# A change to a kernel

A Trainium2 kernel in Tile. Each change is traced through the code before it is run; then its result is given, and at the end why.

## The inputs

From the reference program:

~~~python
D_MODEL = 1024
BATCH = 1
SEQ = 512
DEPTH = 1
DEC_BATCH = 8
DEC_SEQ = 4
PAST_LEN = 1024
PAGE_SIZE = 128
MIX_WIDTH = D_MODEL
HEAD_DIM = 64
RWKV_WIDTH = MIX_WIDTH // 2
RWKV_HEADS = RWKV_WIDTH // HEAD_DIM
ATTN_WIDTH = MIX_WIDTH - RWKV_WIDTH
ATTN_HEADS = ATTN_WIDTH // HEAD_DIM
KV_HEADS = 2
GROUP = ATTN_HEADS // KV_HEADS
DECAY_LORA = 64
AAA_LORA = 64
GATE_LORA = 128
N_RW_COLS = 3 * RWKV_WIDTH + DECAY_LORA + AAA_LORA + GATE_LORA
N_IN_COLS = N_RW_COLS + ATTN_WIDTH + 2 * KV_HEADS * HEAD_DIM
LNX_EPS = 64e-5
WINDOW = 128
ATT_BLOCK = 128
ATTN_SCALE = HEAD_DIM ** -0.5
ROPE_THETA = 500000.0
ROT_DIM = HEAD_DIM // 4
N_META = 16
N_KEYS = 128
N_EXPERTS = N_KEYS * N_KEYS
PEER_HEADS = 8
PEER_TOPK = 16
D_KEY = 256
D_HALF = D_KEY // 2
PEER_BLOCK = 256
NORM_EPS = 1e-5
NEG_INF = -1e30
F32 = jnp.float32
kernel_name = 'hymba_rwkv7_swa_sink_peer_step'
~~~

The reference program's inputs, by name, type and shape:

~~~text
x_prompt: float32 [1, 512, 1024]
x_sample: float32 [8, 4, 1024]
cache_k_win: float32 [1, 8, 128, 2, 64]
cache_v_win: float32 [1, 8, 128, 2, 64]
state_wkv: float32 [1, 8, 8, 64, 64]
state_shift: float32 [1, 8, 1024]
meta_tokens: float32 [16, 1024]
norm1_g: float32 [1, 1024]
w_in: float32 [1, 1024, 2560]
mu_shift: float32 [1, 1792]
w0: float32 [1, 512]
w_lora_w2: float32 [1, 64, 512]
a0: float32 [1, 512]
w_lora_a2: float32 [1, 64, 512]
w_lora_g2: float32 [1, 128, 512]
k_k: float32 [1, 512]
k_a: float32 [1, 512]
r_k: float32 [1, 8, 64]
lnx_w: float32 [1, 512]
lnx_b: float32 [1, 512]
attn_sinks: float32 [1, 8]
w_out: float32 [1, 1024, 1024]
norm2_g: float32 [1, 1024]
w_query: float32 [1, 1024, 2048]
sub_keys: float32 [1, 2, 128, 128]
expert_u: float32 [1, 16384, 1024]
expert_v: float32 [1, 16384, 1024]
final_norm_g: float32 [1024]
~~~

## The kernel

This version passes the check below. Parts that the changes do not touch are left out, as marked.

~~~python
from contextlib import ExitStack
import numpy as np
import concourse.bass as bass
import concourse.tile as tile
from concourse import mybir
from concourse._compat import with_exitstack
F32 = mybir.dt.float32
I32 = mybir.dt.int32
U32 = mybir.dt.uint32
AF = mybir.ActivationFunctionType
OP = mybir.AluOpType
AX = mybir.AxisListType
PSUM = bass.MemoryType.PSUM
D = 1024
# ... lines 15 to 18 left out
HD = 64
NEG = -1e30
DECAY = float(np.exp(-0.5))
SP = 57
NT = 4
GAT = 5
NC = 568
NG = 286
# ... lines 27 to 30 left out
UV = 5
F32R = mybir.dt.float32r
def _constants():
    s = np.arange(128)[:, None]
    t = np.arange(128)[None, :]
    lev = np.stack([((t >> k) & 1 == 1) & ((s >> k) & 1 == 0) & (t >> (k + 1) == s >> (k + 1)) for k in range(6)], 1)
    ak = np.stack([-1.0 * (s < t), 1.0 * (s <= t)], 1)
# ... lines 38 to 47 stand in the diff
    k0 = np.arange(144)[None, :]
    m0 = np.where((q + 16 - k0 >= 0) & (q + 16 - k0 < W), 0.0, NEG)
    b32, s32 = np.arange(32) // 4, np.arange(32) % 4
    cb, cw = np.arange(1024) // 128, np.arange(1024) % 128
    ok = (b32[:, None] == cb[None, :]) & (cw[None, :] >= s32[:, None] + 1)
# ... lines 53 to 63 stand in the diff
    iota16 = np.tile(np.arange(16), (128, 1))
    first = np.tile([0, 16, 32, 40, 48, 52, 56, 60] + list(range(64, 72)), (128, 1))
    hb = (np.arange(128) // 64)
    rks = np.zeros((128, 4, 8))
# ... lines 68 to 80 left out
_CONST, _OFF = _constants()
_MSO = _OFF["ms"][0]
def bc(ap, shape):
    return ap.to_broadcast(shape)
@with_exitstack
def hymba_step(ctx, tc, x_prompt, x_sample, cache_k, cache_v, state_wkv, state_shift, meta, norm1_g, w_in, mu, w0,
# ... lines 87 to 89 left out
    V, A, G, T, DM = nc.vector, nc.scalar, nc.gpsimd, nc.tensor, nc.sync
    uid = [0]
    def _t(pool, tag, bufs, shape, dt=F32):
        uid[0] += 1
        return pool.tile(list(shape), dt, tag=tag, name=f"{tag}_{uid[0]}", bufs=bufs)
    dr = ctx.enter_context(tc.tile_pool(name="dr", bufs=1, space=bass.MemoryType.DRAM))
    mscr = dr.tile([20, 128, NC], F32, name="mscr")
    hscr = dr.tile([NT, 128, D], F32, name="hscr")
    xscr = dr.tile([NT, 128, D], F32, name="xscr")
    hscr_s = dr.tile([32, D], F32, name="hscr_s")
# ... lines 100 to 112 stand in the diff
    def C(name):
        o, shp = _OFF[name]
        n = int(np.prod(shp))
        a = cst[:, o:o + n]
        if len(shp) == 2:
            a = a.rearrange("p (a b) -> p a b", b=shp[1])
        elif len(shp) == 3:
            a = a.rearrange("p (a b c) -> p a b c", b=shp[1], c=shp[2])
        return a
    def transpose(out, in_):
        k = in_.shape[0]
        if in_.shape[1] == 128 and len(in_.shape) == 2:
# ... lines 125 to 151 stand in the diff
        pq = px.enter_context(tc.tile_pool(name="pq", bufs=1, space=PSUM))
        def jps(tag="ps", bufs=8):
            return _t(pq, tag, bufs, [128, 512])
# ... lines 155 to 181 left out
        def put(half, h, rows, pieces):
            p = jps().rearrange("p (a b) -> p a b", a=4)
            for j in range(4):
                k = 4 * half + j
                transpose(p[:, j, 0:rows], h[:rows, k * 128:(k + 1) * 128])
            for c0, n, view in pieces:
                for j in ([None] if n == 128 else range(4)):
                    ks = slice(4 * half, 4 * half + 4) if j is None else 4 * half + j
                    s = p[:, :, c0:c0 + n] if j is None else p[:, j, c0:c0 + n]
                    oH, oL = view(hH[:, ks]), view(hL[:, ks])
                    if j is not None and len(oH.shape) == 3:
                        s = s.rearrange("p (b s) -> p b s", s=oH.shape[2])
                    A.copy(oH, s)
                    V.tensor_tensor(oL, s, oH.bitcast(F32), OP.subtract)
# ... lines 196 to 198 left out
        for half in range(2):
# ... lines 200 to 242 left out
        rksel = cp.tile([128, 4, 8], F32, name="rksel")
# ... lines 244 to 247 left out
        g2s = cp.tile([128, 512], F32, name="g2s")
# ... lines 249 to 252 left out
        DM.dma_start(lnb, lnx_b[0].partition_broadcast(128))
        snk = cp.tile([128, 8], F32, name="snk")
        DM.dma_start(snk, sinks[0].partition_broadcast(128))
        snks = cp.tile([128, 2], F32, name="snks")
# ... lines 257 to 263 stand in the diff
            pv = jps()
            transpose(pv[:, 0:128], skr)
            A.copy(skT[:, c, :], pv[:, 0:128])
        ones = cp.tile([128, 129], F32, name="ones")
        V.memset(ones, 1.0)
        d0s = cp.tile([128, SP], F32, name="d0s")
# ... lines 270 to 277 left out
    def st(tag, bufs, shape, dt=F32):
        return _t(sb, tag, bufs, shape, dt)
    def ax(shape):
        return st("ax", 3, shape)
    def dx(shape):
        return st("dx", 3, shape)
    side, due = [], [0.0]
# ... lines 285 to 291 left out
    def pA():
        beside(RATE)
        return _t(pp, "pA", 1, [128, 512])
    def pB():
        beside(RATE)
        return _t(pp, "pB", 2, [128, 512])
# ... lines 298 to 300 left out
    def pD():
        beside(RATE)
        return _t(pp, "pD", 2, [128, 512])
    def pQ():
        beside(RATE)
        return _t(pp, "pQ", 1, [128, 512])
    def h_transposed(h, rows, put, ps):
        for half in range(2):
            p = ps().rearrange("p (a b) -> p a b", a=4)
            for j in range(4):
                k = 4 * half + j
                transpose(p[:, j, 0:rows], h[:rows, k * 128:(k + 1) * 128])
            put(half, p)
# ... lines 314 to 330 stand in the diff
            T.matmul(pw[:, b, 0:n], lora[0:64, b * 128:(b + 1) * 128], th, start=True, stop=True)
            T.matmul(pz[:, b, 0:n], lora[64:128, b * 128:(b + 1) * 128], m[64:128, 12, :], start=True, stop=True)
        sgt = st("pa", 6, [128, 4, 129])
        sg = sgt.rearrange("p a b -> p (a b)")[:, 0:4 * e].rearrange("p (a b) -> p a b", a=4)
        G.memset(sg[:, :, 0:1], 0.0)
        a = pa()
        for b in range(4):
# ... lines 338 to 349 stand in the diff
        E1 = pa(e)
        A.activation(E1, cs, AF.Exp, scale=-DECAY)
        E2 = cs
        A.activation(E2, cs, AF.Exp, scale=DECAY)
        xr, xk, xv = m[:, 0:4, :], m[:, 4:8, :], m[:, 8:12, :]
# ... lines 355 to 360 left out
        G.tensor_tensor(sq, kk, kk, OP.mult)
        pss = pA()
        T.matmul(pss[:, 0:4 * n], bones, sq.rearrange("p a b -> p (a b)"), start=True, stop=True)
        A.activation(sq.rearrange("p a b -> p (a b)"), pss[:, 0:4 * n], AF.Sqrt)
# ... lines 365 to 394 stand in the diff
        for src, dst in ((AR[:, :, 0, :], None), (bt, Bn), (kt, Kn), (xv, Vn)):
            p = pA()
            for b in range(4):
                transpose(p[:n, b * 128:(b + 1) * 128], src[:, b, :])
            if dst is None:
# ... lines 400 to 427 stand in the diff
                pb_ = pB()[:, 0:4 * n].rearrange("p (a b c) -> p a b c", a=2, b=2)
                pk_ = pB()[:, 0:4 * n].rearrange("p (a b c) -> p a b c", a=2, b=2)
                for bl in range(2):
                    blk = 2 * hg + bl
                    rhs = AR[pb:pb + 64, blk]
                    T.matmul(pb_[:n, bl].rearrange("p a n -> p (a n)"), bt[pb:pb + 64, blk, :], rhs, start=True, stop=True)
                    T.matmul(pk_[:n, bl].rearrange("p a n -> p (a n)"), kt[pb:pb + 64, blk, :], rhs, start=True, stop=True)
                if special:
# ... lines 436 to 453 stand in the diff
            return ml
        def q4():
            return pB()[:, 0:4 * n].rearrange("p (a b) -> p a b", a=4)
        for hg in range(2):
# ... lines 458 to 464 stand in the diff
                pX = q4()
                for q in range(4):
                    transpose(pX[:n, q, :], X[hg][:n, q, :])
# ... lines 468 to 470 left out
            for hg in range(2):
                pP = q4()
                for q in range(4):
                    T.matmul(pP[:n, q, :], mls[hg][:n, q, :], xs[hg][:n, q, :], start=True, stop=True)
                A.copy(xs[hg][:n], pP[:n])
            for hg in range(2):
                pQ = q4()
# ... lines 478 to 484 stand in the diff
                for q in range(4):
                    transpose(pX[:, q, :], X[hg][:, q, :])
# ... lines 487 to 489 left out
            for hg in range(2):
# ... lines 491 to 494 left out
                A.copy(xs[hg][64:128, :, 0:64], pP[64:128, 0:256].rearrange("p (a b) -> p a b", a=4))
            for hg in range(2):
                pQ = pB()
                for q in range(4):
# ... lines 499 to 507 stand in the diff
                for q in range(4):
                    pb = 64 * (q % 2)
                    T.matmul(pW[pb:pb + 64, q // 2, :], RW[:n, 1, 4 * hg + q, :], X[hg][:n, q, :], start=True, stop=True)
                A.copy(W2T[:, 2 * hg:2 * hg + 2, :], pW)
            out.update(W2T=W2T, U=sx[:, 0:512])
        for hg in range(2):
            pW = pB().rearrange("p (a b) -> p a b", a=4)
# ... lines 515 to 520 left out
        for hg in range(2):
# ... lines 522 to 543 left out
        for hg in range(2):
# ... lines 545 to 551 left out
    def gn_out(r, y, ycat):
# ... lines 553 to 556 left out
        mn = small(8, "C")[:n]
        V.tensor_scalar(mn, su, 1.0 / HD, None, OP.mult)
        V.tensor_tensor(y3, y3, bc(mn.unsqueeze(2), [n, 8, 64]), OP.subtract)
        sq = st("gn", 2, [128, 8, 64])[:n]
# ... lines 561 to 567 stand in the diff
        G.tensor_tensor(yf, yf, lnb[:n], OP.add)
        G.tensor_tensor(sq, r["Vn"][:n].rearrange("p (h d) -> p h d", h=8), bc(r["bon"][:n].unsqueeze(2), [n, 8, 64]),
# ... lines 570 to 572 left out
    def wkv_chain(r, l, ycat):
        ends = r["ends"]
        S0 = st("S0", 1, [128, 4, 64])
        V.tensor_tensor(S0, Sst, bc(ends[:, :, 1:2], [128, 4, 64]), OP.mult)
        for hb in range(2):
# ... lines 578 to 587 left out
                     start=True, stop=True)
        Y = st("gn", 2, [128, 512])
# ... lines 590 to 612 stand in the diff
            DM.dma_start(s0i.rearrange("p (h j) -> p h j", h=8), state_wkv[0, b].rearrange("h i j -> i h j"))
            p = pC()
            for blk in range(4):
                transpose(p[:, 64 * blk:64 * blk + 64], s0i[:, 128 * blk:128 * blk + 128])
            for q in range(2):
# ... lines 618 to 624 stand in the diff
        def seqsel(lhsT, pb, blk):
            p = pC()
            T.matmul(p[:n, :], lhsT, s0T[blk][pb:pb + 64, :], start=True, stop=True)
# ... lines 628 to 634 left out
        for h in range(8):
            blk, hb = h // 2, h % 2
# ... lines 637 to 639 left out
        for h in range(8):
            hc = slice(64 * h, 64 * h + 64)
# ... lines 642 to 644 left out
        for h in range(8):
            blk, hb = h // 2, h % 2
# ... lines 647 to 675 left out
    kTA = cp.tile([128, 2, 16 + 512], F32, name="kTA")
    vms = cp.tile([16, 128], F32, name="vms")
    def qkv_nat(qk, rows, ti):
        z = st("qkvn", 2, [128, 832])[:rows]
        p = pC()
        p2 = pC()
        for j in range(4):
            transpose(p[:rows, 128 * j:128 * j + 128], qk[:, j, :])
        for j in range(2):
            transpose(p2[:rows, 128 * j:128 * j + 128], qk[:, 4 + j, :])
        A.copy(z[:, 0:512], p[:rows, :])
        A.copy(z[:, 512:640], p2[:rows, 0:128])
        A.copy(z[:, 704:832], p2[:rows, 128:256])
        x = z[:, 0:640].rearrange("p (h d) -> p h d", d=64)[:, :, 0:16].rearrange("p h (a b) -> p h a b", a=2)
        rp = C("rope")
        co = bc(rp[:rows, ti, 0, :].unsqueeze(1), [rows, 10, 8])
        si = bc(rp[:rows, ti, 1, :].unsqueeze(1), [rows, 10, 8])
        uw = st("rope", 1, [128, 2, 10, 2, 8])[:rows]
        u, w = uw[:, 0], uw[:, 1]
        for a in range(2):
            G.tensor_tensor(u[:, :, a, :], x[:, :, a, :], co, OP.mult)
            G.tensor_tensor(w[:, :, a, :], x[:, :, a, :], si, OP.mult)
        G.tensor_tensor(x[:, :, 0, :], u[:, :, 0, :], w[:, :, 1, :], OP.subtract)
        G.tensor_tensor(x[:, :, 1, :], u[:, :, 1, :], w[:, :, 0, :], OP.add)
        A.copy(z[:, 640:704], z[:, 512:576])
        return z
# ... lines 702 to 721 left out
        qT = st("qT", 1, [128, 4, 128])
        A.copy(qT, pt.rearrange("p (a b) -> p a b", a=4))
        pk = pC()
# ... lines 725 to 770 left out
    def attend_sample(zs, yT):
# ... lines 772 to 776 left out
        for src, dst in ((cache_k, kw_s), (cache_v, vw_s)):
# ... lines 778 to 782 left out
        for half in range(2):
# ... lines 784 to 787 left out
        pk = pC()
# ... lines 789 to 791 left out
        pq_ = pC()
# ... lines 793 to 797 left out
        qT = st("qT", 1, [128, 128])
        A.copy(qT, pq_[:, 0:128])
        mk = dx([128, 1056])
        DM.dma_start(mk, const[:, _MSO:_MSO + 1056])
        for g in range(2):
# ... lines 803 to 826 left out
            PT = st("PT", 2, [32, 128])
# ... lines 828 to 836 left out
    def weights(w, nb):
        wt = st("wst", 2, [128, 8, 128])
        DM.dma_start(wt, w[0][:, nb * 128:(nb + 1) * 128].rearrange("(k p) c -> p k c", p=128))
        return wt
    def top16(src, vals, idx):
        V.max(vals[:, 0:8], src)
        V.max_index(idx[:, 0:8], vals[:, 0:8], src)
# ... lines 844 to 906 stand in the diff
    def halves(rows, nh, tile_):
        return (tile_("vals", [128, 2 * nh, 16])[:rows], tile_("idx", [128, 2 * nh, 16], U32)[:rows])
    def retrieve(vals, idx, rows, nh, dst, tile_):
# ... lines 910 to 914 left out
        cand = tile_("cand", [128, 576])[:rows, 0:72 * nh].rearrange("p (h n) -> p h n", n=72)
        for c0, a0_, na, nb in ((0, 0, 2, 16), (32, 2, 2, 8), (48, 4, 4, 4), (64, 8, 8, 1)):
# ... lines 917 to 919 left out
        top = tile_("top", [128, nh, 16])[:rows]
        sel = tile_("sel", [128, nh, 16], U32)[:rows]
        for h in range(nh):
            top16(cand[:, h, :], top[:, h, :], sel[:, h, :])
        def sm(dt=F32):
            return tile_("sm", [128, nh, 16], dt)[:rows]
# ... lines 926 to 938 left out
        d1 = tile_("d1", [128, nh, 16])[:rows]
        G.tensor_copy(d1[:, :, 0:1], i4[:, :, 0, 0:1])
        G.tensor_tensor(d1[:, :, 1:16], i4[:, :, 0, 1:16], i4[:, :, 0, 0:15], OP.subtract)
        res = dst[0:2] if len(dst) == 3 else [tile_("res", [128, 128])[:, 0:n] for _ in range(2)]
        for h in range(nh):
            for c, eng, tab, pos, op, val in ((0, V, first, pf, OP.is_le, d1), (1, G, iota16, bf, OP.is_equal, i4[:, :, 1, :])):
                eq = tile_("eq", [128, 16, 16])[:rows]
# ... lines 946 to 959 left out
    def experts(h2, ei, gate, nk, acc, fresh):
# ... lines 961 to 973 left out
        def dot(k, u):
            V.tensor_tensor_reduce(out=u, in0=u, in1=h2, scale=1.0, scalar=0.0, op0=OP.mult, op1=OP.add,
                                   accum_out=pre[:, k:k + 1])
# ... lines 977 to 987 left out
    def finish(x2, y, rows, dst, gf, kind="F"):
        rms(x2[:rows], y[:rows], rows, gf, kind)
        DM.dma_start(dst, y[:rows])
# ... lines 991 to 1000 stand in the diff
            G.dma_start(h2S[32 * kg:32 * kg + 32, :], hscr_s)
        box = []
        def mk():
            box.append(px2())
            return box[0]
        yield from experts(h2S, plS[0], plS[1], 32, mk, True)
        xs2 = ph2()
        G.dma_start(xs2[0:32, :], xscr_s)
        for kg in range(4):
            part = box[0]
            if kg:
                part = gat()
                G.dma_start(part[0:32, :], box[0][32 * kg:32 * kg + 32, :])
            V.tensor_tensor(xs2[0:32, :], xs2[0:32, :], part[0:32, :], OP.add)
        finish(xs2, gat(), 32, y_s.rearrange("b s d -> (b s) d"), final_g(gat()))
    def tile_experts(i, ei, ga):
        h2 = ph2()
        G.dma_start(h2, hscr[i])
        box = []
        def mk():
            x2 = px2()
            G.dma_start(x2, xscr[i])
            box.append(x2)
            return x2
        yield from experts(h2, ei, ga, 128, mk, False)
        finish(box[0], gat(), 128, y_p[0, 128 * i:128 * i + 128, :], final_g(gat()))
    def load_qk(c0, n):
        qk = st("qk6", 1, [128, 6, 128])[:, :, 0:n]
# ... lines 1029 to 1051 stand in the diff
        if i == 3:
            DM.dma_start(kw_p[0, 0].rearrange("w g d -> w (g d)"), z[:, 512:640])
            DM.dma_start(vw_p[0, 0].rearrange("w g d -> w (g d)"), z[:, 704:832])
        attend_prompt(i, z, zs.get(i - 1), ycats[i])
    def rest(i):
        yT = dx([128, 8, 128])
# ... lines 1058 to 1107 stand in the diff
    wp = st("gn", 2, [64, 512])
# ... lines 1109 to 1114 stand in the diff
    dp = ctx.enter_context(tc.tile_pool(name="dp", bufs=1, space=PSUM))
    def dt_(tag, bufs, shape, dt=F32):
        return _t(dn, tag, bufs, shape, dt)
# ... lines 1118 to 1122 left out
    for c, dst in enumerate((i1T, i2T, gaT)):
# ... lines 1124 to 1132 left out
        for half in range(2):
# ... lines 1134 to 1171 left out
        for half in range(2):
# ... lines 1173 to 1209 left out
    room = dict(vals=[(0, 0)], idx=[(0, 256)], top=[(0, 512)], sel=[(0, 640)], d1=[(0, 768)], res=[(0, 896), (0, 1024)],
                eq=[(0, 1152), (0, 1408)], sm=[(0, 1664), (0, 1792), (0, 1920), (1, 1024), (1, 1152)],
                cand=[(1, 1280)], sc=[(1, 0), (1, 512)])
    turn = {}
    def late_tile(kind, shape, dt=F32):
# ... lines 1215 to 1219 left out
    top = halves(128, 8, late_tile)
    for g in range(4):
        sc = late_tile("sc", [128, 4, 128])
# ... lines 1223 to 1252 left out
        x2, y = xy[:, 0], xy[:, 1]
        DM.dma_start(x2, xscr[2 + i])
        for half in range(2):
# ... lines 1256 to 1268 left out
def kernel(**inputs):
# ... lines 1270 to 1273 left out
    for name in _INS:
        a = np.ascontiguousarray(inputs[name])
        arrays[f"in_{name}_dram"] = a
        args.append(nc.dram_tensor(f"in_{name}_dram", a.shape, mybir.dt.from_np(a.dtype), kind="ExternalInput").ap())
    arrays["in_const_dram"] = _CONST
    args.append(nc.dram_tensor("in_const_dram", _CONST.shape, F32, kind="ExternalInput").ap())
    for i, shape in enumerate(_OUTS):
        args.append(nc.dram_tensor(f"out_{i}_dram", shape, F32, kind="ExternalOutput").ap())
# ... lines 1282 to 1285 left out
~~~

## The check

Each version is built for the chip and then run in the instruction-level simulator with its race detector on. The run must end, and the outputs must be finite and agree with the reference within bounds. A version can fail by a data race, a semaphore race, a deadlock, NaN or inf, wrong values, a read of memory that it has not written, or a refusal by the build. The simulator fills memory that was never written with NaN and refuses most reads of bytes that still belong to an earlier tile. Tile gives a tile its slot at its first write; tiles of one tag take their slots in the order in which the code first writes them, while other ready work may be reordered; a deadlock over slots is found when the kernel is built.

## Change 1, to the kernel above

~~~diff
--- before.py
+++ after.py
@@ -38,10 +38,9 @@
     seq = np.full(128, -1)
     for b in range(NB):
         seq[5 * b:5 * b + 4] = b
-    seq[40:56] = 8
     same = (seq[:, None] == seq[None, :]) & (seq[:, None] >= 0)
-    spm = np.stack([-1.0 * (same & (s < t)), 1.0 * (same & (s <= t))], 1)[:, :, :56]
-    sel = (seq[:, None] == np.arange(9)[None, :]).astype(np.float32)
+    spm = np.stack([-1.0 * (same & (s < t)), 1.0 * (same & (s <= t))], 1)[:, :, :40]
+    sel = (seq[:, None] == np.arange(8)[None, :]).astype(np.float32)
     q = np.arange(128)[:, None]
     kk = np.arange(256)[None, :]
     m1 = np.where((q + 128 - kk >= 0) & (q + 128 - kk < W), 0.0, NEG)
@@ -53,11 +52,11 @@
     nk = (b32[:, None] == b32[None, :]) & (s32[None, :] <= s32[:, None])
     ms = np.where(np.concatenate([ok, nk], 1), 0.0, NEG)
     ms = np.tile(ms, (4, 1))
-    pos = np.zeros((128, 5))
+    pos = np.zeros((128, 6))
     for i in range(4):
         pos[:, i] = NM + 128 * i + np.arange(128)
     pos[:32, 4] = 1024 + s32
-    pos[32:48, 4] = np.arange(16)
+    pos[:16, 5] = np.arange(16)
     inv = (np.float32(500000.0) ** (-np.arange(0, 16, 2, dtype=np.float32) / np.float32(16))).astype(np.float32)
     ang = pos.astype(np.float32)[:, :, None] * inv
     rope = np.stack([np.cos(ang), np.sin(ang)], 2).astype(np.float32)
@@ -100,13 +99,21 @@
     xscr_s = dr.tile([32, D], F32, name="xscr_s")
     sscr = dr.tile([32, 16, 128], F32, name="sscr")
     s1scr = dr.tile([128, 16, 128], F32, name="s1scr")
+    yscr = dr.tile([NT - 1, 128, D], F32, name="yscr")
+    yscr_s = dr.tile([128, 8, 32], F32, name="yscr_s")
     p0 = ctx.enter_context(tc.tile_pool(name="p0", bufs=1))
-    fr = ctx.enter_context(ExitStack())
+    kx = ctx.enter_context(ExitStack())
+    kp = kx.enter_context(tc.tile_pool(name="kp", bufs=1))
+    fr = kx.enter_context(ExitStack())
     cp = fr.enter_context(tc.tile_pool(name="cp", bufs=1))
     def small(n, kind, dt=F32):
         return _t(p0, "s" + kind, 4 if kind in "ABR" else 9, [128, 8], dt)[:, 0:n]
     def gat(shape=(128, D)):
         return _t(p0, "gat", GAT, shape)
+    def px2():
+        return _t(p0, "x2", 1, [128, D])
+    def ph2():
+        return _t(p0, "h2", 1, [128, D])
     ident = p0.tile([128, 128], F32, name="ident")
     DM.dma_start(ident, const[:, _OFF["ident"][0]:_OFF["ident"][0] + 128])
     cst = cp.tile([128, _MSO], F32, name="cst")
@@ -125,27 +132,18 @@
             T.transpose(out, in_, ident[:k, :k])
         else:
             T.matmul(out, in_, ident[:k, :k], start=True, stop=True)
+    epsn, epsg = (p0.tile([128, 1], F32, name=f"eps{i}") for i in range(2))
+    V.memset(epsn, 1e-5)
+    V.memset(epsg, 64e-5)
     def rsqrt(x, n, rows, mul, eps, kind):
-        v = small(n, kind)[:rows]
-        V.tensor_scalar(v, x, mul, eps, OP.mult, OP.add)
-        ti = small(n, kind, I32)[:rows]
-        V.tensor_scalar(ti, v.bitcast(I32), 1, None, OP.logical_shift_right)
-        yi = small(n, kind, I32)[:rows]
-        V.tensor_scalar(yi, ti, -1, 0x5F3759DF, OP.mult, OP.add)
-        y = yi.bitcast(F32)
-        for _ in range(3):
-            a = small(n, kind)[:rows]
-            V.tensor_tensor(a, y, y, OP.mult)
-            b = small(n, kind)[:rows]
-            V.scalar_tensor_tensor(b, a, -0.5, v, OP.mult, OP.mult)
-            y2 = small(n, kind)[:rows]
-            V.scalar_tensor_tensor(y2, b, 1.5, y, OP.add, OP.mult)
-            y = y2
+        y = small(n, kind)[:rows]
+        A.activation(y, x, AF.Sqrt, scale=mul, bias=eps[:rows])
+        V.reciprocal(y, y)
         return y
     def rms(x, out, rows, g, kind="D", junk=None):
         ss = small(1, kind)[:rows]
         A.activation(out if junk is None else junk, x, AF.Square, accum_out=ss)
-        r = rsqrt(ss, 1, rows, 1.0 / D, 1e-5, kind)
+        r = rsqrt(ss, 1, rows, 1.0 / D, epsn, kind)
         V.scalar_tensor_tensor(out, x, r, g[:rows], OP.mult, OP.mult)
     with ExitStack() as px:
         pj = px.enter_context(tc.tile_pool(name="pj", bufs=1))
@@ -257,7 +255,7 @@
         for hl in range(4):
             DM.dma_start(snks[32 * hl:32 * hl + 32, :],
                          sinks[0].rearrange("(g h) -> h g", g=2)[hl].partition_broadcast(32))
-        skT = cp.tile([128, 2, 128], F32, name="skT")
+        skT = kp.tile([128, 2, 128], F32, name="skT")
         for c in range(2):
             skr = _t(pj, "skr", 2, [128, 128])
             DM.dma_start(skr, sub_keys[0, c])
@@ -314,17 +312,19 @@
     Sst = cp.tile([128, 4, 64], F32, name="Sst")
     Sbd = cp.tile([128, 4, 2, 64], F32, name="Sbd")
     V.memset(Sbd, 0.0)
-    def rwkv_prep(c0, special):
-        n = 56 if special else 128
+    def rwkv_prep(c0, n):
+        special, meta_ = n == 40, n == 16
         e = n + 1
-        m = st("m14", 1, [128, 14, 128])[:, :, 0:n]
+        room = [gat(), gat(), gat()] if n < 128 else None
+        m = (ax([128, 14, 16]) if meta_ else st("m14", 1, [128, 14, 128]))[:, :, 0:n]
         DM.dma_start(m, mscr[0:14, :, c0:c0 + n].rearrange("k p c -> p k c"))
         def pa(n_=n):
             return st("pa", 6, [128, 4, 129])[:, :, 0:n_]
         th = st("th", 1, [64, 128])[:, 0:n]
         A.activation(th, m[0:64, 12, :], AF.Tanh)
-        gT = st("gT", 1, [128, 128])[:, 0:n]
-        A.activation(gT, m[:, 13, :], AF.Sigmoid)
+        if not meta_:
+            gT = st("gT", 1, [128, 128])[:, 0:n]
+            A.activation(gT, m[:, 13, :], AF.Sigmoid)
         pw = pA().rearrange("p (a b) -> p a b", a=4)
         pz = pA().rearrange("p (a b) -> p a b", a=4)
         for b in range(4):
@@ -338,12 +338,12 @@
             A.activation(sg[:, b, 1:e], pw[:, b, 0:n], AF.Sigmoid, bias=w0_c[:, b:b + 1])
             A.activation(a[:, b, :], pz[:, b, 0:n], AF.Sigmoid, bias=a0_c[:, b:b + 1])
         if special:
-            V.memset(sg[:, :, 5:45:5], 0.0)
+            V.memset(sg[:, :, 5:41:5], 0.0)
         cst_ = st("pa", 6, [128, 4, 129])
         cs = cst_.rearrange("p a b -> p (a b)")[:, 0:4 * e].rearrange("p (a b) -> p a b", a=4)
         for b in range(4):
-            V.tensor_tensor_scan(cs[:, b, :], d0s if special else ones, sg[:, b, :], 0.0, OP.mult, OP.add)
-        if not special:
+            V.tensor_tensor_scan(cs[:, b, :], (d0s if special else ones)[:, 0:e], sg[:, b, :], 0.0, OP.mult, OP.add)
+        if n == 128:
             mid = small(4, "A")
             V.tensor_copy(mid, cs[:, :, 64])
             V.tensor_tensor(cs, cs, bc(mid.unsqueeze(2), [128, 4, e]), OP.subtract)
@@ -365,30 +365,38 @@
         V.tensor_scalar(sq, sq, 1e-12, None, OP.max)
         V.reciprocal(sq, sq)
         V.tensor_tensor(kk, kk, sq, OP.mult)
-        bt = st("bt", 1, [128, 4, 128])[:, :, 0:n]
-        kt = st("kt", 1, [128, 4, 128])[:, :, 0:n]
+        if meta_:
+            bt, kt = (room[2][:, o:o + 64].rearrange("p (a b) -> p a b", b=n) for o in (512, 576))
+            AR = room[2][:, 640:768].rearrange("p (a c b) -> p a c b", a=4, c=2)
+        else:
+            bt = st("bt", 1, [128, 4, 128])[:, :, 0:n]
+            kt = st("kt", 1, [128, 4, 128])[:, :, 0:n]
+            if special:
+                own = px2()
+                AR = own[:, 672:992].rearrange("p (a c b) -> p a c b", a=4, c=2)
+            else:
+                AR = st("AR", 1, [128, 4, 2, 128])
         V.scalar_tensor_tensor(kt, a, -1.0, bch(ka_c), OP.add, OP.mult)
         V.scalar_tensor_tensor(kt, kt, 1.0, xk, OP.add, OP.mult)
-        rk = pa()
-        G.tensor_tensor(rk, xr, kt, OP.mult)
+        if not meta_:
+            rk = pa()
+            G.tensor_tensor(rk, xr, kt, OP.mult)
         G.tensor_tensor(bt, kk, a, OP.mult)
-        if special:
-            AR = st("h2T", 1, [128, 4, 2, 56])
-        else:
-            AR = st("AR", 1, [128, 4, 2, 128])
         V.tensor_tensor(AR[:, :, 0, :], kk, E1[:, :, 0:n], OP.mult)
         G.tensor_tensor(AR[:, :, 1, :], xr, E1[:, :, 1:e], OP.mult)
         V.tensor_tensor(bt, bt, E2[:, :, 1:e], OP.mult)
         V.tensor_tensor(kt, kt, E2[:, :, 1:e], OP.mult)
-        pbn = pA()
-        for b in range(4):
-            T.matmul(pbn[:n, 0:8], rk[:, b, :], rksel[:, b, :], start=(b == 0), stop=(b == 3))
-        bon = small(8, "B")
-        V.tensor_copy(bon[:n], pbn[:n, 0:8])
-        if special:
-            RW = dx([128, 2, 8, 64])
-            bk, vg = dx([128, 2, 512]), dx([128, 2, 512])
-            Bn, Kn, Vn, gn = bk[:, 0], bk[:, 1], vg[:, 0], vg[:, 1]
+        bon = gn = None
+        if not meta_:
+            pbn = pA()
+            for b in range(4):
+                T.matmul(pbn[:n, 0:8], rk[:, b, :], rksel[:, b, :], start=(b == 0), stop=(b == 3))
+            bon = small(8, "B")
+            V.tensor_copy(bon[:n], pbn[:n, 0:8])
+        if n < 128:
+            RW = room[0].rearrange("p (c h d) -> p c h d", c=2, h=8)
+            Bn, Kn, Vn = room[1][:, 0:512], room[1][:, 512:1024], room[2][:, 0:512]
+            gn = room[2][:, 512:1024] if special else None
         else:
             RW = st("RW", 1, [128, 2, 8, 64])
             Bn, Kn, Vn, gn = (st(x, 1, [128, 512]) for x in ("Bn", "Kn", "Vn", "g"))
@@ -400,28 +408,36 @@
                 A.mul(RW[:n, 1], p[:n].rearrange("p (h d) -> p h d", h=8), -1.0)
             else:
                 A.copy(dst[:n], p[:n])
-        p = pA()
-        T.matmul(p[:n, :], gT, g2s, start=True, stop=True)
-        A.copy(gn[:n], p[:n])
+        if not meta_:
+            p = pA()
+            T.matmul(p[:n, :], gT, g2s, start=True, stop=True)
+            A.copy(gn[:n], p[:n])
         if special:
-            ends = st("endS", 1, [128, 4, 9])
-            V.tensor_copy(ends[:, :, 0:8], E1[:, :, 4:40:5])
-            V.tensor_copy(ends[:, :, 8:9], E1[:, :, 56:57])
+            ends = st("endS", 1, [128, 4, 8])
+            V.tensor_copy(ends, E1[:, :, 4:40:5])
         else:
             ends = small(8, "A").rearrange("p (a b) -> p a b", b=2)
-            V.tensor_copy(ends[:, :, 0:1], E1[:, :, 128:129])
+            V.tensor_copy(ends[:, :, 0:1], E1[:, :, n:e])
             V.tensor_copy(ends[:, :, 1:2], E2[:, :, 0:1])
-        return dict(n=n, AR=AR, bt=bt, kt=kt, RW=RW, Bn=Bn, Kn=Kn, Vn=Vn, bon=bon, g=gn, ends=ends)
-    def wkv_local(r, special):
+        return dict(n=n, own=own if special else None, AR=AR, bt=bt, kt=kt, RW=RW, Bn=Bn, Kn=Kn, Vn=Vn, bon=bon, g=gn, ends=ends)
+    def wkv_local(r):
         n, AR, bt, kt, RW = r["n"], r["AR"], r["bt"], r["kt"], r["RW"]
         Bn, Kn, Vn = r["Bn"], r["Kn"], r["Vn"]
+        special, meta_ = n == 40, n == 16
         lev = C("lev")
-        m_ak = C("spm")[:n] if special else C("ak")
-        Yl = st("PT", 2, [128, 8, 64]) if special else st("Yl", 1, [128, 8, 64])
+        m_ak = C("spm")[:n] if special else C("ak")[:n, :, 0:n]
+        if special:
+            ys = ph2()
+            Yl = ys[:, 0:512].rearrange("p (a b) -> p a b", b=64)
+        elif not meta_:
+            Yl = st("Yl", 1, [128, 8, 64])
         LT, RB, X = [], [], []
         for hg in range(2):
             LTa = st("LT", 2, [128, 4, 128])[:, :, 0:n]
-            RBT = st("sco" if special else "RB", 2, [128, 4, 128])[:, :, 0:n]
+            if special:
+                RBT = ys[:, 512 + 160 * hg:672 + 160 * hg].rearrange("p (a b) -> p a b", b=n)
+            elif not meta_:
+                RBT = st("RB", 2, [128, 4, 128])
             for hb in range(2):
                 pb = 64 * hb
                 AK = st("AK", 1, [128, 2, 2, 128])[:, :, :, 0:n]
@@ -436,18 +452,21 @@
                     V.tensor_tensor(LTa[:n, hb:4:2, :], pb_[:n, :, 0, :], bc(m_ak[:, 0:1, :], [n, 2, n]), OP.mult)
                 else:
                     A.mul(LTa[:n, hb:4:2, :], pb_[:n, :, 0, :], -1.0)
-                V.tensor_tensor(RBT[:n, hb:4:2, :], pb_[:n, :, 1, :], bc(m_ak[:, 1:2, :], [n, 2, n]), OP.mult)
+                if not meta_:
+                    V.tensor_tensor(RBT[:n, hb:4:2, :], pb_[:n, :, 1, :], bc(m_ak[:, 1:2, :], [n, 2, n]), OP.mult)
                 V.tensor_tensor(AK[:n], pk_[:n], bc(m_ak.unsqueeze(1), [n, 2, 2, n]), OP.mult)
                 pr = pB()[:, 0:256].rearrange("p (a b c) -> p a b c", a=2, b=2)
-                for c in range(2):
+                for c in range(1 if meta_ else 2):
                     for bl in range(2):
                         h = 4 * hg + 2 * bl + hb
                         T.matmul(pr[:n, c, bl, :], AK[:n, bl, c, :], Vn[:n, 64 * h:64 * h + 64], start=True, stop=True)
                 hs = slice(4 * hg + hb, 4 * hg + hb + 3, 2)
                 A.copy(RW[:n, 0, hs, :], pr[:n, 0])
-                A.copy(Yl[:n, hs, :], pr[:n, 1])
+                if not meta_:
+                    A.copy(Yl[:n, hs, :], pr[:n, 1])
             LT.append(LTa)
-            RB.append(RBT)
+            if not meta_:
+                RB.append(RBT)
         def level(hg, k):
             ml = st("ml", 2, [128, 4, 128])[:, :, 0:n]
             G.tensor_tensor(ml[:n], LT[hg][:n], bc(lev[:n, k:k + 1, 0:n], [n, 4, n]), OP.mult)
@@ -458,7 +477,7 @@
             XT = st("XT", 2, [128, 4, 128])[:, :, 0:n]
             G.tensor_tensor(XT[:n], level(hg, 0)[:n], bc(ident[:n, 0:n].unsqueeze(1), [n, 4, n]), OP.add)
             X.append(XT)
-        for k in range(1, 6):
+        for k in range(1, 4 if meta_ else 6):
             mls = [level(hg, k) for hg in range(2)]
             xs = []
             for hg in range(2):
@@ -478,7 +497,7 @@
                 for q in range(4):
                     T.matmul(pQ[:n, q, :], xs[hg][:n, q, :], X[hg][:n, q, :], start=True, stop=True)
                 V.tensor_tensor(X[hg][:n], pQ[:n], X[hg][:n], OP.add)
-        if not special:
+        if n == 128:
             xs = []
             for hg in range(2):
                 pX = q4()
@@ -499,9 +518,16 @@
                     T.matmul(pQ[0:64, 64 * q:64 * q + 64], xs[hg][64:128, q, 0:64], X[hg][64:128, q, 64:128], start=True,
                              stop=True)
                 V.tensor_copy(X[hg][0:64, :, 64:128], pQ[0:64, 0:256].rearrange("p (a b) -> p a b", a=4))
+        if meta_:
+            for hg in range(2):
+                pW = pB()[:, 0:256].rearrange("p (a b) -> p a b", a=4)
+                for q in range(4):
+                    T.matmul(pW[:n, q, :], X[hg][:n, q, :], RW[:n, 0, 4 * hg + q, :], start=True, stop=True)
+                A.copy(RW[:n, 0, 4 * hg:4 * hg + 4, :], pW[:n])
+            return None
         out = dict(Yl=Yl, RB=RB)
         if special:
-            sx = st("wst", 2, [128, 1024])
+            sx = r["own"]
             W2T = sx[:, 512:512 + 4 * n].rearrange("p (a b) -> p a b", a=4)
             for hg in range(2):
                 pW = pB()[:, 0:2 * n].rearrange("p (a b) -> p a b", a=2)
@@ -561,7 +587,7 @@
         A.activation(sq, y3, AF.Square)
         vs = small(8, "C")[:n]
         V.tensor_reduce(vs, sq, AX.X, OP.add)
-        rs = rsqrt(vs, 8, n, 1.0 / HD, 64e-5, "C")
+        rs = rsqrt(vs, 8, n, 1.0 / HD, epsg, "C")
         V.tensor_tensor(y3, y3, bc(rs.unsqueeze(2), [n, 8, 64]), OP.mult)
         yf = y[:n]
         G.tensor_tensor(yf, yf, lnw[:n], OP.mult)
@@ -590,23 +616,19 @@
         V.tensor_tensor(Y, pY, l["Yl"].rearrange("p a b -> p (a b)"), OP.add)
         gn_out(r, Y, ycat)
     def meta_state(r):
-        n = 56
-        s8 = C("sel")[:n, 8:9]
-        mk = ax([128, 2, 512])
-        G.tensor_scalar(mk[:n, 0].rearrange("p (h d) -> p h d", h=8), r["RW"][:n, 0], s8, None, OP.mult)
-        G.tensor_scalar(mk[:n, 1], r["Vn"][:n], s8, None, OP.mult)
+        n = r["n"]
         pm = pC()
         for blk in range(4):
             for hb in range(2):
                 h = 2 * blk + hb
                 hc = slice(64 * h, 64 * h + 64)
                 o = pm[64 * hb:64 * hb + 64, 64 * blk:64 * blk + 64]
-                T.matmul(o, r["Bn"][:n, hc], mk[:n, 0, hc], start=True, stop=False)
-                T.matmul(o, r["Kn"][:n, hc], mk[:n, 1, hc], start=False, stop=True)
-        V.tensor_tensor(Sst, pm[:, 0:256].rearrange("p (a b) -> p a b", a=4), bc(r["ends"][:, :, 8:9], [128, 4, 64]),
+                T.matmul(o, r["Bn"][:n, hc], r["RW"][:n, 0, h, :], start=True, stop=False)
+                T.matmul(o, r["Kn"][:n, hc], r["Vn"][:n, hc], start=False, stop=True)
+        V.tensor_tensor(Sst, pm[:, 0:256].rearrange("p (a b) -> p a b", a=4), bc(r["ends"][:, :, 0:1], [128, 4, 64]),
                         OP.mult)
     def sample_s0():
-        s0 = [ax([128, 2, 512]) for _ in range(2)]
+        s0 = [gat((128, 2, 512)) for _ in range(2)]
         s0T = [s0[b // 2][:, b % 2, :] for b in range(4)]
         for b in range(NB):
             s0i = st("gn", 2, [64, 512])
@@ -618,7 +640,7 @@
                 A.copy(s0[q][:, :, 64 * b:64 * b + 64], p[:, 128 * q:128 * q + 128].rearrange("p (a i) -> p a i", a=2))
         return s0T
     def sample_state(r, l, s0T):
-        n = 56
+        n = r["n"]
         Bn, Kn, Vn, RW, AR, ends = r["Bn"], r["Kn"], r["Vn"], r["RW"], r["AR"], r["ends"]
         Yl, RB = l["Yl"], l["RB"]
         sel = C("sel")
@@ -844,63 +866,42 @@
         V.match_replace(src, vals[:, 0:8], src, -3.0e38)
         V.max(vals[:, 8:16], src)
         V.max_index(idx[:, 8:16], vals[:, 8:16], src)
-    def mix_and_retrieve(items):
-        x2s = []
-        for yT, rows, src, xs, hs, dst in items:
-            x2 = (dx if rows == 128 else ax)([128, D])
-            DM.dma_start(x2[:rows], src)
-            x2s.append(x2)
+    def mix_and_retrieve(yT, i, places):
+        x2 = dx([128, D])
+        DM.dma_start(x2, x_prompt[0, 128 * i:128 * i + 128, :])
         for nb in range(8):
             wt = weights(w_out, nb)
-            for (yT, rows, *_), x2 in zip(items, x2s):
-                p = pD()
-                for k in range(8):
-                    T.matmul(p[:rows, 0:128], yT[:, k, :], wt[:, k, :], start=(k == 0), stop=(k == 7))
-                o = x2[:rows, nb * 128:(nb + 1) * 128]
-                V.tensor_tensor(o, o, p[:rows, 0:128], OP.add)
+            p = pD()
+            for k in range(8):
+                T.matmul(p[:, 0:128], yT[:, k, :], wt[:, k, :], start=(k == 0), stop=(k == 7))
+            o = x2[:, nb * 128:(nb + 1) * 128]
+            V.tensor_tensor(o, o, p[:, 0:128], OP.add)
         g2v = dx([128, D])
         DM.dma_start(g2v, norm2_g[0].partition_broadcast(128))
-        junk = items[-1][0].rearrange("p a b -> p (a b)")
-        tot = sum(it[1] for it in items)
-        h2T = st("h2T", 1, [128, 8, 160])[:, :, 0:tot]
-        offs = []
-        c0 = 0
-        for (yT, rows, src, xs, hs, dst), x2 in zip(items, x2s):
-            DM.dma_start(xs, x2[:rows])
-            rms(x2[:rows], x2[:rows], rows, g2v, "E", junk[:rows])
-            DM.dma_start(hs, x2[:rows])
-            def put(half, p, c0=c0, rows=rows):
-                A.copy(h2T[:, 4 * half:4 * half + 4, c0:c0 + rows], p[:, :, 0:rows])
-            h_transposed(x2, rows, put, pD)
-            offs.append(c0)
-            c0 += rows
-        per = 4 // len(items)
-        top = None
-        for g in range(16 // per):
-            pq_ = pQ().rearrange("p (i j n) -> p i j n", i=len(items), j=per)
-            for j in range(per):
-                hc = per * g + j
+        DM.dma_start(xscr[i], x2)
+        rms(x2, x2, 128, g2v, "E", yT.rearrange("p a b -> p (a b)"))
+        DM.dma_start(hscr[i], x2)
+        h2T = st("h2T", 1, [128, 8, 128])
+        def put(half, p):
+            A.copy(h2T[:, 4 * half:4 * half + 4, :], p)
+        h_transposed(x2, 128, put, pD)
+        top = halves(128, 8, front_tile)
+        for g in range(4):
+            pq_ = pQ().rearrange("p (j n) -> p j n", j=4)
+            for j in range(4):
+                hc = 4 * g + j
                 wt = weights(w_query, hc)
                 p = pD()
                 for k in range(8):
-                    T.matmul(p[:, 0:tot], wt[:, k, :], h2T[:, k, :], start=(k == 0), stop=(k == 7))
-                qT = st("qq", 2, [128, 160])[:, 0:tot]
-                A.copy(qT, p[:, 0:tot])
-                for x, (it, o) in enumerate(zip(items, offs)):
-                    rows = it[1]
-                    T.matmul(pq_[:rows, x, j, :], qT[:, o:o + rows], skT[:, hc % 2, :], start=True, stop=True)
-            for x, it in enumerate(items):
-                rows, dst = it[1], it[5]
-                sc = st("sco", 2, [128, 576])[:rows, 0:128 * per].rearrange("p (j n) -> p j n", n=128)
-                A.copy(sc, pq_[:rows, x])
-                if isinstance(dst, bass.AP):
-                    DM.dma_start(dst[:, per * g:per * g + per, :], sc)
-                    continue
-                top = top or halves(rows, 8, front_tile)
-                for j in range(per):
-                    top16(sc[:, j, :], top[0][:, per * g + j, :], top[1][:, per * g + j, :])
-        if top:
-            retrieve(*top, 128, 8, items[0][5], front_tile)
+                    T.matmul(p[:, 0:128], wt[:, k, :], h2T[:, k, :], start=(k == 0), stop=(k == 7))
+                qT = st("qq", 2, [128, 128])
+                A.copy(qT, p[:, 0:128])
+                T.matmul(pq_[:, j, :], qT, skT[:, hc % 2, :], start=True, stop=True)
+            sc = st("sco", 2, [128, 576])[:, 0:512].rearrange("p (j n) -> p j n", n=128)
+            A.copy(sc, pq_)
+            for j in range(4):
+                top16(sc[:, j, :], top[0][:, 4 * g + j, :], top[1][:, 4 * g + j, :])
+        retrieve(*top, 128, 8, places, front_tile)
     def front_tile(kind, shape, dt=F32):
         return st(*dict(vals=("vals", 1), idx=("idxu", 1), top=("top", 1), sel=("sel", 1), sm=("hl", 4), cand=("sco", 2),
                         eq=("ce", 2), res=("res", 2), d1=("d1", 1))[kind], shape, dt)
@@ -991,10 +992,6 @@
     def final_g(t):
         G.dma_start(t, fin_g.partition_broadcast(128))
         return t
-    def px2():
-        return _t(p0, "x2", 1, [128, D])
-    def ph2():
-        return _t(p0, "h2", 1, [128, D])
     def sample_experts():
         h2S = ph2()
         for kg in range(4):
@@ -1029,23 +1026,22 @@
         DM.dma_start(qk, mscr[14:20, :, c0:c0 + n].rearrange("k p c -> p k c"))
         return qk
     def sample_qk():
-        t = load_qk(0, 56)
-        qk = st("PT", 2, [128, 6, 48])
+        t = load_qk(0, 40)
+        qk = st("PT", 2, [128, 6, 32])
         for j in range(6):
-            A.copy(qk[:, j, 0:32].rearrange("p (b s) -> p b s", s=4),
-                   t[:, j, 0:40].rearrange("p (b f) -> p b f", f=5)[:, :, 0:4])
-        A.copy(qk[:, :, 32:48], t[:, :, 40:56])
+            A.copy(qk[:, j, :].rearrange("p (b s) -> p b s", s=4),
+                   t[:, j, :].rearrange("p (b f) -> p b f", f=5)[:, :, 0:4])
         return qk
     def place(c):
         return _t(p0, "ei" + c, 1, [128, 128], I32), _t(p0, "ga" + c, 1, [128, 128])
     plS, pl0, pl1 = place("s"), place("0"), place("1")
     dsel = [[_t(p0, f"dsel{i}{c}", 1, [128, 128]) for c in range(3)] for i in range(2)]
-    dests = [pl0, s1scr, dsel[0], dsel[1]]
     ycats, zs = {}, {}
     def recur(i):
-        r = rwkv_prep(SP - 1 + 128 * i, False)
-        l = wkv_local(r, False)
-        ycats[i] = ax([128, D])
+        r = rwkv_prep(SP - 1 + 128 * i, 128)
+        l = wkv_local(r)
+        if i not in ycats:
+            ycats[i] = ax([128, D])
         wkv_chain(r, l, ycats[i])
     def attend(i):
         z = zs[i] = qkv_nat(load_qk(SP - 1 + 128 * i, 128), 128, i)
@@ -1058,50 +1054,42 @@
         def put(half, p):
             A.copy(yT[:, 4 * half:4 * half + 4, :], p)
         h_transposed(ycats[i], 128, put, pC)
-        it = [(yT, 128, x_prompt[0, 128 * i:128 * i + 128, :], xscr[i], hscr[i], dests[i])]
-        if i == 1:
-            it.insert(0, (yTs, 32, x_sample.rearrange("b s d -> (b s) d"), xscr_s, hscr_s, sscr))
-        mix_and_retrieve(it)
-    s0T = sample_s0()
-    r = rwkv_prep(0, True)
-    l = wkv_local(r, True)
+        mix_and_retrieve(yT, i, pl0)
+    r = rwkv_prep(40, 16)
+    wkv_local(r)
     meta_state(r)
-    zS = qkv_nat(sample_qk(), 48, 4)
-    DM.dma_start(vms, zS[32:48, 704:832])
+    zM = qkv_nat(load_qk(40, 16), 16, 5)
+    DM.dma_start(vms, zM[:, 704:832])
     pk = pC()
     for v_ in range(2):
-        transpose(pk[:, 64 * v_:64 * v_ + 48], zS[:, 512 + 64 * v_:640 + 64 * v_])
-    A.copy(kTA[:, :, 0:16], pk[:, 0:128].rearrange("p (a b) -> p a b", a=2)[:, :, 32:48])
+        transpose(pk[:, 64 * v_:64 * v_ + 16], zM[:, 512 + 64 * v_:640 + 64 * v_])
+    A.copy(kTA[:, :, 0:16], pk[:, 0:128].rearrange("p (a b) -> p a b", a=2)[:, :, 0:16])
+    ycats[0] = ax([128, D])
     recur(0)
+    attend(0)
+    rest(0)
+    s0T = sample_s0()
+    r = rwkv_prep(0, 40)
+    l = wkv_local(r)
     ycS = sample_state(r, l, s0T)
     yTs = st("yTs", 1, [128, 8, 32])
     p = pC().rearrange("p (a b) -> p a b", a=4)
     for j in range(4):
-        transpose(p[:, j, 0:56], ycS[0:56, 128 * j:128 * j + 128])
+        transpose(p[:, j, 0:40], ycS[0:40, 128 * j:128 * j + 128])
     for j in range(4):
         A.copy(yTs[:, j, :].rearrange("p (b s) -> p b s", s=4),
                p[:, j, 0:40].rearrange("p (b f) -> p b f", f=5)[:, :, 0:4])
-    attend(0)
+    side.append(tile_experts(0, *pl0))
+    zS = qkv_nat(sample_qk(), 32, 4)
     recur(1)
-    rest(0)
-    side.append(tile_experts(0, *pl0))
     attend_sample(zS, yTs)
+    DM.dma_start(yscr_s, yTs)
     attend(1)
-    recur(2)
-    rest(1)
-    sc = st("sco", 2, [128, 576])[:, 0:512].rearrange("p (j n) -> p j n", n=128)
-    for kg in range(4):
-        DM.dma_start(sc[32 * kg:32 * kg + 32], sscr[:, 4 * kg:4 * kg + 4, :])
-    top = halves(128, 2, front_tile)
-    for j in range(4):
-        top16(sc[:, j, :], top[0][:, j, :], top[1][:, j, :])
-    retrieve(*top, 128, 2, plS, front_tile)
-    side.append(sample_experts())
-    attend(2)
-    recur(3)
-    rest(2)
-    attend(3)
-    rest(3)
+    DM.dma_start(yscr[0], ycats[1])
+    for i in (2, 3):
+        recur(i)
+        attend(i)
+        DM.dma_start(yscr[i - 1], ycats[i])
     pz = pC()
     for blk in range(4):
         transpose(pz[0:64, 128 * blk:128 * blk + 128], Sst[:, blk, :])
@@ -1109,6 +1097,90 @@
     A.copy(wp, pz[0:64, :])
     DM.dma_start(wkv_p[0, 0].rearrange("h i j -> i h j"), wp.rearrange("p (h j) -> p h j", h=8))
     fr.close()
+    with ExitStack() as rx:
+        rq = rx.enter_context(tc.tile_pool(name="rq", bufs=1))
+        rp = rx.enter_context(tc.tile_pool(name="rp", bufs=1, space=PSUM))
+        def rt(tag, bufs, shape, dt=F32):
+            return _t(rq, tag, bufs, shape, dt)
+        def rw():
+            return _t(rp, "w", 4, [128, 512])
+        items = [(x_prompt[0, 128 * i:128 * i + 128, :], 128, xscr[i], hscr[i]) for i in (1, 2, 3)]
+        items.insert(0, (x_sample.rearrange("b s d -> (b s) d"), 32, xscr_s, hscr_s))
+        wo = []
+        for half in range(2):
+            wt = rt("wo", 2, [128, 8, 512])
+            DM.dma_start(wt, w_out[0][:, 512 * half:512 * half + 512].rearrange("(k p) c -> p k c", p=128))
+            wo.append(wt)
+        g2v = rt("g2v", 1, [128, D])
+        DM.dma_start(g2v, norm2_g[0].partition_broadcast(128))
+        h2T = rt("h2T", 1, [128, 8, 416])
+        offs = (0, 32, 160, 288)
+        ss = rt("ss", 1, [128, 4])
+        V.memset(ss, 1.0)
+        x2s = []
+        for t, (src, rows, xs, hs) in enumerate(items):
+            x2 = rt("x2", 4, [128, D])[:rows]
+            DM.dma_start(x2, src)
+            yT = rt("yT", 2, [128, 8, rows])
+            if t == 0:
+                DM.dma_start(yT, yscr_s)
+            else:
+                yc = rt("yc", 2, [128, D])
+                DM.dma_start(yc, yscr[t - 1])
+                def put(half, p, yT=yT):
+                    A.copy(yT[:, 4 * half:4 * half + 4, :], p)
+                h_transposed(yc, 128, put, rw)
+            for half in range(2):
+                p = rw()
+                for k in range(8):
+                    T.matmul(p[:rows], yT[:, k, :], wo[half][:, k, :], start=(k == 0), stop=(k == 7))
+                o = x2[:, 512 * half:512 * half + 512]
+                V.tensor_tensor(o, o, p[:rows], OP.add)
+            DM.dma_start(xs, x2)
+            A.activation(rt("junk", 1, [128, D])[:rows], x2, AF.Square, accum_out=ss[:rows, t:t + 1])
+            x2s.append(x2)
+        r = rsqrt(ss, 4, 128, 1.0 / D, epsn, "E")
+        for t, ((src, rows, xs, hs), x2, c0) in enumerate(zip(items, x2s, offs)):
+            V.scalar_tensor_tensor(x2, x2, r[:rows, t:t + 1], g2v[:rows], OP.mult, OP.mult)
+            DM.dma_start(hs, x2)
+            def put(half, p, c0=c0, rows=rows):
+                A.copy(h2T[:, 4 * half:4 * half + 4, c0:c0 + rows], p[:, :, 0:rows])
+            h_transposed(x2, rows, put, rw)
+        def rq_tile(kind, shape, dt=F32):
+            return rt(kind, dict(vals=2, idx=2, top=2, sel=2, sm=4, cand=2, eq=2, d1=2)[kind], shape, dt)
+        tops = [None, None] + [halves(128, 8, rq_tile) for _ in range(2)]
+        for g in range(4):
+            ps = [_t(rp, f"s{t}", 1, [128, 512]).rearrange("p (j n) -> p j n", j=4) for t in range(4)]
+            for j in range(4):
+                hc = 4 * g + j
+                wt = rt("wq", 6, [128, 8, 128])
+                DM.dma_start(wt, w_query[0][:, hc * 128:hc * 128 + 128].rearrange("(k p) c -> p k c", p=128))
+                p = rw()
+                for k in range(8):
+                    T.matmul(p[:, 0:416], wt[:, k, :], h2T[:, k, :], start=(k == 0), stop=(k == 7))
+                qT = rt("qq", 2, [128, 416])
+                A.copy(qT, p[:, 0:416])
+                for (_, rows, *_), c0, p in zip(items, offs, ps):
+                    T.matmul(p[:rows, j, :], qT[:, c0:c0 + rows], skT[:, hc % 2, :], start=True, stop=True)
+            for t, ((_, rows, *_), p) in enumerate(zip(items, ps)):
+                sc = rt("sco", 6, [128, 4, 128])[:rows]
+                A.copy(sc, p[:rows])
+                if t < 2:
+                    DM.dma_start((sscr, s1scr)[t][:, 4 * g:4 * g + 4, :], sc)
+                    continue
+                for j in range(4):
+                    top16(sc[:, j, :], tops[t][0][:, 4 * g + j, :], tops[t][1][:, 4 * g + j, :])
+        sc = rt("sco", 6, [128, 4, 128])
+        for kg in range(4):
+            DM.dma_start(sc[32 * kg:32 * kg + 32], sscr[:, 4 * kg:4 * kg + 4, :])
+        top = halves(128, 2, rq_tile)
+        for j in range(4):
+            top16(sc[:, j, :], top[0][:, j, :], top[1][:, j, :])
+        retrieve(*top, 128, 2, plS, lambda kind, *a: rt("res", 2, *a) if kind == "res" else rq_tile(kind, *a))
+        side.append(sample_experts())
+        for t in (2, 3):
+            retrieve(*tops[t], 128, 8, dsel[t - 2], rq_tile)
+    kx.close()
     ND = 256
     NJ = 64
     dn = ctx.enter_context(tc.tile_pool(name="dn", bufs=1))
~~~

### Trace

1. The diff in order.
- Constants: `spm` narrows to 40 columns, `sel` to 8, `pos` grows to 6 (meta tokens move to row 5).
- DRAM `yscr`, `yscr_s` are new; pool `kp` holds `skT`; `px2`/`ph2` move up.
- `rsqrt` becomes a Sqrt activation with bias tile `epsn`/`epsg`, then a reciprocal.
- `rwkv_prep(c0, n)` and `wkv_local(r)` split n = 40 (sample), 16 (meta) and 128; storage moves to `gat`, `x2`, `h2`, `ax`.
- `meta_state` reads RW and Vn directly; `sample_s0` moves to `gat`.
- `mix_and_retrieve` serves tile 0 only.
- The main order is meta, tile 0, sample, tiles 1 to 3.
- A new block `rx` after `fr.close()` does output mixing, queries and retrieval for the sample rows and tiles 1 to 3, with pools `rq` (SBUF) and `rp` (PSUM).

2. Constants. `sg[:, :, 5:41:5]` touches 5, 10, ..., 40: eight columns in a width of 41. `E1[:, :, 4:40:5]` gives 4, ..., 39, also eight, matching `ends` [128, 4, 8]. The lines that build `d0s` are left out, but it has 57 columns and the slice 0:41 fits.

3. `rsqrt`. Are the bias bytes written? `V.memset(epsn, 1e-5)` and `V.memset(epsg, 64e-5)` stand before the first use, in `p0`, which stays open. The Trainium skill says an ACTIVATE computes func(scale * in + bias) and may take a [128,1] bias. In `rx`, `ss` is first set to 1.0, so rows 32 to 127 of column 0 are finite under `rsqrt(ss, 4, 128, ...)`. This closes.

4. Packing for n = 16. `room[2]`: Vn 0:512, bt 512:576, kt 576:640, AR 640:768 (4*2*16 = 128). No overlap. For n = 40: `own` has U 0:512, W2T 512:672, AR 672:992 (320 columns). `ys` has Yl 0:512 and RBT 512:672 and 672:832. All fit in 1024. Gate `gn` is `room[2][:, 512:1024]`, only in the special case, where bt and kt have tiles of their own.

5. Meta algebra. Levels 0 to 3 cover 16 positions; `range(1, 4)` does that. LT is the negated product, later masked by `lev`, as on the 128 path. The final matmul has X as `lhsT`, so it gives `X^T RW`, the transpose of the form `RW^T X` for W2T. Then `A.copy(RW[:n, 0, ...], pW[:n])` is what `meta_state` reads. `ends[:, :, 0:1]` is `E1[:, :, 16:17]`. The values agree.

6. `gat` has 5 slots. Meta takes 3 and frees them after `meta_state`; `sample_s0` takes 2 and the sample prep 3, so 5. Expert work is appended to `side` only after `sample_state`, so `x2` and `h2` (one slot each) pass from the sample step to the experts in order. Some of `sample_state` is left out; the printed lines show no sixth holder.

7. `qkvn` has 2 slots. Written in order: zM, z0, zS, z1. At z1, z0 is still needed by `attend_prompt(1, ...)`, and zS is read for the last time in `attend_sample`, which the code puts before `attend(1)`. So z1 takes the slot of zS, and z2 that of z0. zM has 16 rows; `kTA[:, :, 0:16]` reads pk columns 0:16 and 64:80, exactly those transposed.

8. PSUM in `rx`: tag `w` has 4 banks and `s0` to `s3` one each, 8 in all. Query output is 416 columns, under 512. Each score bank receives four single matmuls in separate column ranges, so the clear of written bits by `start=True` costs nothing. Offsets 0, 32, 160, 288 end at 416.

9. SBUF in `rq`: wo 32 KiB, wq 24, x2 16, sco 12, h2T 13, and about 30 of others; with `cp` and the other front pools closed, no near limit shows.

10. Slots for retrieval in `rx`. `rq_tile` gives `dict(vals=2, idx=2, top=2, sel=2, sm=4, cand=2, eq=2, d1=2)`. The line `tops = [None, None] + [halves(128, 8, rq_tile) for _ in range(2)]` makes two tiles of tag `vals` and two of `idx`. In the g loop, at g = 0, t = 2 the first `top16` writes `tops[2]`, taking slot 0 of each; t = 3 writes `tops[3]`, taking slot 1. At g = 1, 2 and 3 both are filled further (places 4 to 15). Both stay needed until `retrieve(*tops[t], 128, 8, dsel[t - 2], rq_tile)`, the last lines of the block.

11. Before that comes `top = halves(128, 2, rq_tile)`: tag `vals`, shape [128, 4, 16], a third tile of the tag. Its first write is `top16(sc[:, j, :], top[0][:, j, :], ...)` at j = 0, where `V.max` needs a slot. Both are held. Are they possibly free by then? A tile's release depends on all its accessors, and `retrieve` of `tops[2]` and `tops[3]` are accessors still to come.

12. Could the scheduler run `retrieve(*tops[2], ...)` early to free a slot? It is ready once its data are. But that call creates `cand` through `rq_tile` and builds it from its `vals`; the filling lines are left out, though the loop over `(c0, a0_, na, nb)` and the later `top16(cand[:, h, :], ...)` show that candidates are made of the two halves' values. Tag `cand` is first written in code order: the sample call `retrieve(*top, 128, 2, plS, ...)` stands before, so its `cand` comes first, and that one needs `top`. The same order holds for `top`, `sel`, `d1` and `eq`.

13. The cycle is: sample `vals` waits for the release of `tops[2]` or `tops[3]`; that release waits for their retrieval; their `cand` waits behind the sample's `cand`; the sample's `cand` waits for sample `vals`. The special lambda alters only `res`, so it does not help. `idx` has the same shortage. In the old code each retrieval followed its own halves, so one slot of `vals` sufficed.

14. Remaining places. `kx.close()` follows the block and `skT` is in `kp`, so it lives through it. `yscr_s` and `yscr` are written by DMA from complete tiles (`yTs`, `ycats`) before the reads in `rx`; Tile orders the accesses of one DRAM tile. `side.append(sample_experts())` comes after plS is filled.

15. Weighing. The arithmetic, packing and PSUM use close. The slot count in step 13 does not: three tiles of `vals` must live at once in two slots, and no legal reorder breaks the cycle. The forecast is a deadlock over slots, found while the kernel is built, before any value is computed.

Verdict before the run: it deadlocks (chance of passing: 5 in 100).

### Result

The version deadlocked.

~~~text
DeadlockException: Deadlock detected!
Tile vals_1463_6871 (needed by I-6873, InstMax from kernel.py::864) is waiting for a slot of tag 'vals' of pool 'rq' (bufs=2); all of that tag's slots are held by vals_1378_6374, vals_1380_6376.
If the tiles on a line above must be live at the same time, raise bufs= for their tag or give some of them another tag.
  line 1354, in kernel: with tile.TileContext(nc) as tc:
~~~

## Trying a fix

Steps 10 to 13 found it: `vals_1378_6374` and `vals_1380_6376` are the two `tops` tiles filling `bufs=2`; `vals_1463_6871`, wanted by `InstMax` I-6873, is the sample's. A repair needs three slots, and likewise for `idx`; raising both counts preserves the order of retrieval.

~~~diff
--- before.py
+++ after.py
@@ -1148,5 +1148,5 @@
             h_transposed(x2, rows, put, rw)
         def rq_tile(kind, shape, dt=F32):
-            return rt(kind, dict(vals=2, idx=2, top=2, sel=2, sm=4, cand=2, eq=2, d1=2)[kind], shape, dt)
+            return rt(kind, dict(vals=3, idx=3, top=2, sel=2, sm=4, cand=2, eq=2, d1=2)[kind], shape, dt)
         tops = [None, None] + [halves(128, 8, rq_tile) for _ in range(2)]
         for g in range(4):
~~~

Three pairs of `vals` and `idx` now fit together, so the sample's first `top16` needs no earlier release and the cycle opens. Two more slots of 16 * 16 * 4 bytes add 2 KiB per partition; the printed `rq` tiles come to roughly 145 KiB, beside about 40 in `p0` and `kp`, under the usable 208. The tags inside `retrieve` turn over call by call. A hidden fault in the later dense phase or in the values remains the main risk. Chance of passing: 82 in 100.

The patched version passed the check.

The run confirms that three slots for each of `vals` and `idx` let the build finish and the outputs agree; the patched version was not run on a chip. It cures the fault, with the change kept whole, for 2 KiB per partition. Neither count was tested alone. That the tags inside `retrieve` turn over call by call rests in part on left-out lines of it; the run bears it out. "A repair needs three slots" is too strong: retrieving `tops[2]` and `tops[3]` before the sample's first `top16` would also free slots.

## Why change 1 failed

The rule that decides comes from the check's own text: tiles of one tag are first written in code order, so the scheduler may not move a later retrieval's `cand` ahead of the sample's. Before the change `front_tile` gave `vals` a single slot, and that was enough because each `retrieve` followed its own `halves` and stood in the code before the next set was filled.

On a chip. The build stops while the instructions are being ordered, so no program exists and nothing reaches a chip.

The trace in hindsight. Steps 10 to 13 decided it. The message confirms the shortage of `vals` in steps 10 and 11; the order over `cand` in steps 12 and 13 follows from the code and is not in the message. Two steps are false in a detail that the verdict does not rest on. Step 1 says that the block `rx` does retrieval for tiles 1 to 3, but there tile 1's scores are only stored to `s1scr`, and just the sample rows and tiles 2 and 3 are retrieved; it also calls column 5 of `pos` a row. Step 9 has "about 30 of others": recounted from the printed shapes, the other `rq` tags come to about 44 KiB (`yT` 8, `yc` 8, `g2v` 4, `junk` 4, `qq` 3.25, and about 16.5 for the retrieval tags). Its claim about the limit is not affected, and the patched version, with 2 KiB more, built.

The result settles that the scheduler found no order that frees a slot. That `idx` would run short too, as step 13 says, follows from the code; the patched version raised both counts at once, so no run shows it. Step 12 relied in part on left-out lines of `retrieve`, which it said; step 6 likewise for `sample_state`.

To carry over. When sets of tiles stay live until a later stage and another set of the same tag is first written in between, count the live tiles against `bufs` at each first write, and check whether the code order of the other tags in the later stage lets the early sets be released first.
